# A change to a kernel

A Trainium2 kernel in raw Bass for eight cores. Each change is traced through the code before it is run; then its result is given, and at the end why.

## The inputs

From the reference program:

~~~python
D_MODEL = 1024
BATCH = 16
SEQ = 2048
DEPTH = 1
HEAD_DIM = 64
ROPE_DIM = HEAD_DIM // 4
ROPE_THETA = 500000.0
Q_BLOCK = 128
NSA_HEADS = 8
NSA_GROUPS = 2
NSA_HPG = NSA_HEADS // NSA_GROUPS
CMP_LEN = 32
CMP_STRIDE = 16
CMP_HIDDEN = 256
SLC_LEN = 64
SLC_TOPK = 8
WINDOW = 512
FORCE_BONUS = 1.0e4
DIFF_HEADS = 4
DIFF_V_DIM = 2 * HEAD_DIM
FFN_HIDDEN = ((8 * D_MODEL // 3 + 255) // 256) * 256
DEEPNORM_ALPHA = (2 * DEPTH) ** 0.25
DEEPNORM_BETA = (8 * DEPTH) ** -0.25
NEG = -1.0e30
LN_EPS = 1e-5
RMS_EPS = 1e-5
NSA_Q = NSA_HEADS * HEAD_DIM
NSA_KV = NSA_GROUPS * HEAD_DIM
DIFF_QK = DIFF_HEADS * 2 * HEAD_DIM
DIFF_V = DIFF_HEADS * DIFF_V_DIM
IN_WIDTHS = (NSA_Q, NSA_KV, NSA_KV, NSA_KV, NSA_KV, NSA_KV, NSA_KV, 3 * NSA_HEADS,
             DIFF_QK, DIFF_QK, DIFF_V, 2 * D_MODEL)
IN_IS_VALUE = (False, False, True, False, True, False, True, False, False, False, True, False)
def setup_inputs(seed: int = 0) -> dict:
    key = jax.random.key(seed)
    ks = jax.random.split(key, 20)
    D = D_MODEL
    beta = DEEPNORM_BETA
    def nrm(k, shape, scale):
        return jax.random.normal(k, shape, jnp.float32) * scale
    x = nrm(ks[0], (BATCH, SEQ, D), 1.0)
    in_keys = jax.random.split(ks[1], len(IN_WIDTHS))
    w_in = jnp.concatenate(
        [nrm(kk, (DEPTH, D, w), D ** -0.5 * (beta if is_v else 1.0))
         for kk, w, is_v in zip(in_keys, IN_WIDTHS, IN_IS_VALUE)], axis=-1)
    cmp_pe = nrm(ks[2], (DEPTH, 2, CMP_LEN, HEAD_DIM), 0.1)
    cmp_w1 = nrm(ks[3], (DEPTH, 2, CMP_LEN * HEAD_DIM, CMP_HIDDEN), (CMP_LEN * HEAD_DIM) ** -0.5)
    cmp_b1 = nrm(ks[4], (DEPTH, 2, CMP_HIDDEN), 0.01)
    cmp_w2 = nrm(ks[5], (DEPTH, 2, CMP_HIDDEN, HEAD_DIM), CMP_HIDDEN ** -0.5)
    diff_lambda = nrm(ks[6], (DEPTH, 4, HEAD_DIM), 0.1)
    diff_norm_g = 1.0 + nrm(ks[7], (DEPTH, DIFF_V_DIM), 0.01)
    w_branch_a = nrm(ks[8], (DEPTH, NSA_Q, D), NSA_Q ** -0.5 * beta)
    w_branch_b = nrm(ks[9], (DEPTH, DIFF_V, D), DIFF_V ** -0.5 * beta)
    w_o = nrm(ks[10], (DEPTH, D, D), D ** -0.5 * beta)
    ln1_g = 1.0 + nrm(ks[11], (DEPTH, D), 0.01)
    ln1_b = nrm(ks[12], (DEPTH, D), 0.01)
    w_gate_up = nrm(ks[13], (DEPTH, D, 2 * FFN_HIDDEN), D ** -0.5 * beta)
    w_down = nrm(ks[14], (DEPTH, FFN_HIDDEN, D), FFN_HIDDEN ** -0.5 * beta)
    ln2_g = 1.0 + nrm(ks[15], (DEPTH, D), 0.01)
    ln2_b = nrm(ks[16], (DEPTH, D), 0.01)
    return {"x": x, "w_in": w_in, "cmp_pe": cmp_pe, "cmp_w1": cmp_w1, "cmp_b1": cmp_b1,
            "cmp_w2": cmp_w2, "diff_lambda": diff_lambda, "diff_norm_g": diff_norm_g,
            "w_branch_a": w_branch_a, "w_branch_b": w_branch_b, "w_o": w_o,
            "ln1_g": ln1_g, "ln1_b": ln1_b, "w_gate_up": w_gate_up, "w_down": w_down,
            "ln2_g": ln2_g, "ln2_b": ln2_b}
~~~

## The kernel

This version passes the check below. Parts that the changes do not touch are left out, as marked.

~~~python
import itertools
import math
from contextlib import ExitStack
import numpy as np
import concourse.bass as bass
import concourse.mybir as mybir
from concourse.bass_utils import run_bass_kernel_spmd
F32 = mybir.dt.float32
BF16 = mybir.dt.bfloat16
AF = mybir.ActivationFunctionType
ALU = mybir.AluOpType
AX = mybir.AxisListType
SEQ = 2048
DM = 1024
NTT = 16
NQ = 4
# ... lines 17 to 37 left out
def prep_shared(inp):
# ... lines 39 to 63 left out
    w1 = np.asarray(inp["cmp_w1"], np.float32)[0]
    w1r = w1.reshape(2, 16, 128, 2, 128).transpose(0, 3, 2, 1, 4)
    out["w1"] = np.ascontiguousarray(w1r.reshape(4, 128, 16, 128))
    w2 = np.asarray(inp["cmp_w2"], np.float32)[0]
    w2k = np.concatenate([w2[0], w2[0]], axis=1)
    out["w2k"] = _kmajor(w2k)
    out["w2v"] = _kmajor(w2[1])
# ... lines 71 to 79 stand in the diff
    for n in ("ln1_g", "ln1_b", "ln2_g", "ln2_b"):
        v = np.asarray(inp[n], np.float32)[0].reshape(1, DM)
        out[n] = np.ascontiguousarray(np.broadcast_to(v, (128, DM)))
# ... lines 83 to 85 left out
def make_consts():
# ... lines 87 to 92 left out
    half = 8
# ... lines 94 to 111 left out
    cs = np.arange(127)[:, None] * 16
# ... lines 113 to 120 left out
        tt = n * 128 + np.arange(128)
# ... lines 122 to 128 left out
    c["seladdc"] = addc.reshape(128, 512)
    _CONSTS = c
    return c
IN_SHAPES = {
    "x": [NSEQ * SEQ, DM],
    "wn": [128, 8, 10 * 128], "wnv": [128, 8, 280],
# ... lines 135 to 141 stand in the diff
    "efull": [32, SEQ], "ovaug": [128, 33], "selvalid": [128, 512],
    "seladdc": [128, 512],
}
KB = 1024
# ... lines 146 to 154 stand in the diff
    "w2": "wbuf2 dwbuf2 mwbuf2", "w3": "wbuf3 dwbuf3 mwbuf3",
    "ln_g": "lng flng", "ln_b": "lnb flnb",
}
SEM_OF = {signal: sem for sem, signals in SHARED.items() for signal in signals.split()}
class Marks:
    def __init__(self, nc, es, known):
        self.nc, self.es, self.known = nc, es, known
# ... lines 162 to 168 left out
    def tick(self, name, point, by=1):
        sem, of = self.sem(name), SEM_OF.get(name, name)
        self.count[of] += by
        self.values[name, point] = self.count[of]
        return sem, by
    def land(self, name, point):
        return self.tick(name, point, 16)
    def at(self, name, point):
        return self.sem(name), self.known.get((name, point), 1)
def build_nc():
    first = bass.Bass("TRN2", target_bir_lowering=False)
# ... lines 180 to 185 left out
UNITS = [(kind, j, tg) for kind, j in [("r", 0), ("r", 1), ("c", 0), ("c", 1)] + [("q", j) for j in range(4)]
         + [("k", 0), ("k", 1)] for tg in range(4)]
FREED = {"r": ("un_v",), "q": ("un_v",), "c": ("un_v", "un_a"), "k": ("un_v", "un_a")}
NPT = 6
# ... lines 190 to 193 left out
def nsa_steps(s):
    units = [(s, g, Q) for g in range(2) for Q in range(NQ)]
    out = []
    def head_banks(u, hh):
        Q = u[2]
# ... lines 199 to 207 left out
    def add(segs, **more):
# ... lines 209 to 214 left out
    for i, u in enumerate(units):
        base = []
        for hh in range(4):
            banks = head_banks(u, hh)
            left = {kind: sum(x[0] == kind for bank in banks for x in bank) for kind in ("win", "sel")}
            full = dict(left)
# ... lines 221 to 237 left out
        ends = [n for n in range(n0, len(out)) for x in out[n]["segs"] if x[0] == "sel" and x[10]]
        out[ends[1] + 3]["yT"].append((u, 0))
        if i:
            out[n0 + 2]["yT"].append((units[i - 1], 1))
    for n, st in enumerate(out):
        st["key"] = (s, n)
# ... lines 244 to 249 stand in the diff
    jj, tg = FF_HEAD[m] if m < len(FF_HEAD) else (m // 4, m % 4)
    return jj, tg, 2 if m < 4 else (m + 1) % 3
def ff_last(half, jj):
    return FF_HEAD.index((jj, 3)) if half == 0 and jj < 3 else 4 * jj + 3
NDT = 6
def diff_steps(s):
    out = []
    ends = []
    for H in range(4):
        for Q in range(NQ):
            d = [(4 * Q + o, 128 * o) for o in range(4)]
            every = [[(kb, 0, 0, False)] for kb in range(4 * Q)]
            every += [[(*d[0], 0, True)], [(*d[1], 0, True), (*d[3], 384, True)], [(*d[2], 0, True)]]
# ... lines 263 to 274 stand in the diff
    tick, land, at = M.tick, M.land, M.at
    D = {n: nc.dram_tensor(n, shp, F32, kind="ExternalInput").ap() for n, shp in IN_SHAPES.items()}
    out_d = nc.dram_tensor("out", [NSEQ * SEQ, DM], F32, kind="ExternalOutput").ap()
    pe, act, dve, pool, sp = nc.tensor, nc.scalar, nc.vector, nc.gpsimd, nc.sync
    where = {}
    def region(name, lo, hi):
        where[name] = [BASE + int(lo * KB), BASE + int(hi * KB)]
    def place(reg, name, shape, dt):
        n = 4 if dt == F32 else 2
        for d_ in shape[1:]:
            n *= d_
        off = (where[reg][0] + 63) // 64 * 64
        assert off + n <= where[reg][1], (name, off + n - where[reg][1])
        where[reg][0] = off + n
        return nc.alloc_sbuf_tensor_at(name, shape, dt, offset=off, align_bytes=64).ap()
    ps = es.enter_context(nc.psum_tensor("ps", [128, 8, 512], F32))
    def pb(i):
        return ps[:, i, :]
# ... lines 293 to 310 left out
    xT = place("xT", "xT", [128, 8, SEQ], BF16)
# ... lines 312 to 316 left out
    YA = place("y", "YA", [128, 4, SEQ], BF16)
    YB = place("y", "YB", [128, 4, SEQ], BF16)
# ... lines 319 to 321 left out
    KE = [place("nsa", f"KE{g}", [128, SEQ], BF16) for g in range(2)]
    KW = [place("nsa", f"KW{g}", [128, SEQ], BF16) for g in range(2)]
# ... lines 324 to 330 left out
    ropes = place("rope", "ropes", [128, SEQ], F32)
    region("wbuf", 199, 207.5)
    wbuf = [place("wbuf", f"wbuf{i}", [128, 8, 128], BF16) for i in range(4)]
    region("np0", 36, 68)
    region("np1", 144, 170.5)
    w1h = [place("np0", f"w1h{i}", [128, 16, 128], BF16) for i in range(4)]
# ... lines 337 to 343 stand in the diff
    b1 = place("np1", "b1", [128, 4], F32)
    hb = [place("np1", f"hb{i}", [128, 1], F32) for i in range(4)]
    gT = place("np1", "gT", [128, 4, 2, 128], BF16)
    region("np2", 191, 199)
# ... lines 348 to 354 left out
    PT = [place("na1", f"PT{i}", [128, 1024], BF16) for i in range(NPT)]
# ... lines 356 to 366 left out
    QD = place("dif", "QD", [128, 4, SEQ], BF16)
    KD = place("dif", "KD", [128, 4, SEQ], BF16)
# ... lines 369 to 378 left out
    DT = [place("da", f"DT{i}", [128, 1024], BF16) for i in range(NDT)]
    ac = place("da", "ac", [128, 3, 387], F32)
    od = [place("da", f"od{i}", [128, 4, 128], F32) for i in range(3)]
    sqd = place("da", "sqd", [128, 4, 128], F32)
    ydb = [place("da", f"ydb{i}", [128, 4, 128], BF16) for i in range(2)]
    r8 = [place("da", f"r8{i}", [128, 9], F32) for i in range(2)]
# ... lines 385 to 390 stand in the diff
    sg0 = [place("mg", f"sg0{i}", [128, 512], BF16) for i in range(2)]
    sg1 = [place("mg", f"sg1{i}", [128, 512], BF16) for i in range(2)]
    t0_ = [place("mg", f"mt0{i}", [128, 512], F32) for i in range(2)]
    t1_ = [place("mg", f"mt1{i}", [128, 512], F32) for i in range(2)]
    region("mgw", 147, 164)
    region("mgv", 187, 195)
    WA = place("mgw", "WA", [128, 4, 1024], BF16)
    WB = place("mgw", "WB", [128, 4, 1024], BF16)
    mwbuf = [place("mgv", f"mwbuf{i}", [128, 8, 128], BF16) for i in range(4)]
# ... lines 400 to 402 left out
    h1T = place("h1", "h1T", [128, 8, SEQ], BF16)
# ... lines 404 to 412 left out
    hbf = [place("wo0", f"hbf{i}", [128, DM], BF16) for i in range(2)]
# ... lines 414 to 417 left out
    AT = place("ff0", "AT", [128, 11, SEQ], BF16)
    flng = place("ff0", "flng", [128, DM], F32)
    flnb = place("ff0", "flnb", [128, DM], F32)
    wgub = [place("ff2", f"wgub{i}", [128, 8, 256], BF16) for i in range(3)]
    WDN = place("ff1", "WDN", [128, 11, 1024], BF16)
    sgt = [place("ff3", f"sgt{i}", [128, 512], BF16) for i in range(2)]
# ... lines 424 to 429 stand in the diff
        return D["x"][s * SEQ + tt * 128:s * SEQ + (tt + 1) * 128, :]
    def out_rows(s, tt):
        return out_d[s * SEQ + tt * 128:s * SEQ + (tt + 1) * 128, :]
    def end_stage(eng, name, s, k):
        eng.drain().then_inc(*tick("end_" + name, (s, k)))
        for other in ("pe", "act", "dve", "pool", "sp"):
            if other != name:
                eng.wait_ge(*at("end_" + other, (s, k)))
    def proj(bank, w, tg, width=128):
        for k in range(8):
            mm = pe.matmul(pb(bank)[0:width, :], lhsT=w[:, k, :], rhs=xT[:, k, tg * 512:(tg + 1) * 512],
                           start=k == 0, stop=k == 7)
        return mm
# ... lines 443 to 445 left out
        sp.dma_start(out=xf[tt % 3][:], in_=x_rows(s, tt)).then_inc(*land(f"xf{tt % 3}", (s, tt)))
# ... lines 447 to 456 left out
        act.copy(out=xb[tt % 2][:], in_=xf[tt % 3][:]).then_inc(*tick("xb", (s, tt)))
    def x_keep(eng, s, tt, bank):
        eng.wait_ge(*at("xpose", (s, tt)))
        to, got = xT[:, :, tt * 128:(tt + 1) * 128], pbf(bank).rearrange("p (k t) -> p k t", k=8)
# ... lines 461 to 463 left out
            dve.tensor_copy(out=to, in_=got).then_inc(*tick("xT", (s, tt)))
    def pe_x(s):
        for tt in range(NTT):
# ... lines 467 to 471 left out
        for tt in range(NTT):
# ... lines 473 to 475 left out
        for tt in range(NTT):
# ... lines 477 to 483 left out
        for tt in range(NTT):
            x_load(s, tt)
        end_stage(sp, "sp", s, "x")
    def np_weights(s, u):
        if u >= 4:
            pool.wait_ge(*at("proj", (s, 4 * (u - 4) + 3)))
        pool.dma_start(out=wbuf[u % 4][:], in_=D["wn"][:, :, u * 128:(u + 1) * 128],
                       max_dma_last_dim=2048).then_inc(*land(f"wbuf{u % 4}", (s, u)))
# ... lines 492 to 499 left out
    def pe_np(s):
        for n in range(40):
            kind, j, tg = UNITS[n]
            if tg == 0:
                pe.wait_ge(*at(f"wbuf{n // 4 % 4}", (s, n // 4)))
            if n >= 8:
                for who in FREED[UNITS[n - 8][0]]:
                    pe.wait_ge(*at(who, (s, n - 8)))
            proj(n % 8, wbuf[n // 4 % 4], tg).then_inc(*tick("proj", (s, n)))
        for who in ("un_v", "un_a"):
            pe.wait_ge(*at(who, (s, 15)))
        pe.wait_ge(*at("pet0", s))
        pe.wait_ge(*at("pet1", s))
        for it in range(4):
            kv, hc = it // 2, it % 2
            pe.wait_ge(*at(f"w1h{it}", s))
            for who in ("un_v", "un_a"):
# ... lines 517 to 523 stand in the diff
            bk = tt % 4
            if tt < 4:
                for who in ("un_v", "un_a"):
                    pe.wait_ge(*at(who, (s, 32 + tt)))
# ... lines 528 to 533 left out
        pe.wait_ge(*at("w2k", s))
# ... lines 535 to 547 left out
        end_stage(pe, "pe", s, "np")
    def np_copies(eng, copy, who, s, n):
        kind, j, tg = UNITS[n]
        g = 0 if eng is act else 1
# ... lines 552 to 560 stand in the diff
        for n in range(40):
            kind, j, tg = UNITS[n]
            if kind == "q":
                act.wait_ge(*at("proj", (s, n)))
                act.copy(out=QU[j][:, tg * 512:(tg + 1) * 512], in_=pb(n % 8)).then_inc(*tick("un_a", (s, n)))
            elif kind != "r":
                np_copies(act, act.copy, "un_a", s, n)
        act.wait_ge(*at("vones", (s, 1)))
        for tt in range(NTT):
# ... lines 570 to 574 left out
            if 2 <= tt < 6:
                it = tt - 2
                act.wait_ge(*at("x2", (s, it, 2)))
                act.activation(out=sgm[it % 2][:], in_=x2[it % 2][:], func=AF.Sigmoid,
                               scale=2.0 * math.sqrt(2.0 / math.pi)).then_inc(*tick("sgm", (s, it)))
# ... lines 580 to 583 left out
    def dve_np(s):
# ... lines 585 to 596 left out
        for n in range(40):
            kind, j, tg = UNITS[n]
            cs = slice(tg * 512, (tg + 1) * 512)
            p_ = pb(n % 8)
# ... lines 601 to 611 left out
        def gate(it):
            dve.wait_ge(*at("sgm", (s, it)))
            dve.tensor_tensor(out=gT[:, it].rearrange("p g j -> p (g j)"), in0=xh[it][:], in1=sgm[it % 2][:],
                              op=ALU.mult).then_inc(*tick("gT", (s, it)))
        for it in range(4):
# ... lines 617 to 619 left out
        for it in range(4):
# ... lines 621 to 640 left out
        end_stage(dve, "dve", s, "np")
    def pool_np(s):
        for g in range(2):
            pool.memset(VC[g][:], 0.0)
        pool.drain().then_inc(*tick("vones", (s, 0)))
# ... lines 646 to 652 stand in the diff
        for u in range(4, 8):
            np_weights(s, u)
        for it in range(2, 4):
            pool.dma_start(out=w1h[it][:], in_=D["w1"][it], max_dma_last_dim=2048).then_inc(*land(f"w1h{it}", s))
        pool.wait_ge(*at("vones", (s, 0)))
        for g in range(2):
            pool.dma_start(out=VC[g][:, 64:97], in_=D["ovaug"], max_dma_last_dim=2048).then_inc(*land(f"ov{g}", s))
        for g in range(2):
            pool.dma_start(out=KE[g][64:96, :], in_=D["efull"], max_dma_last_dim=2048).then_inc(*land(f"ke{g}", s))
        pool.dma_start(out=wnv[:], in_=D["wnv"], max_dma_last_dim=2048).then_inc(*land("wnv", s))
# ... lines 663 to 669 left out
    def sp_np(s):
        sp.dma_start(out=ropec[:], in_=D["ropec"]).then_inc(*land("ropec", s))
        sp.dma_start(out=ropes[:], in_=D["ropes"]).then_inc(*land("ropes", s))
        sp.dma_start(out=b1[:], in_=D["b1"]).then_inc(*land("b1", s))
        sp.dma_start(out=selvalid[:].rearrange("p n j -> p (n j)"), in_=D["selvalid"]).then_inc(*land("selvalid", s))
        sp.dma_start(out=seladdc[:].rearrange("p n j -> p (n j)"), in_=D["seladdc"]).then_inc(*land("seladdc", s))
# ... lines 676 to 682 left out
        for j in range(2):
            sp.wait_ge(*at("un_v", (s, 32 + 4 * j + 3)))
            sp.wait_ge(*at("un_a", (s, 32 + 4 * j + 3)))
            for g in range(2):
                to = (KE, KW)[j][g]
# ... lines 688 to 692 left out
    def pe_na(s):
        steps = nsa_steps(s)
# ... lines 695 to 761 left out
        steps = nsa_steps(s)
        for n, st in enumerate(steps):
# ... lines 764 to 772 left out
        steps = nsa_steps(s)
# ... lines 774 to 776 left out
        for n, st in enumerate(steps):
# ... lines 778 to 795 left out
    def dve_na(s):
        steps = nsa_steps(s)
        dve.wait_ge(*at("selvalid", s))
        dve.wait_ge(*at("seladdc", s))
        turn = itertools.count()
# ... lines 801 to 843 left out
        def masks(u):
            s_, g, Q = u
            cs = slice(Q * 512, (Q + 1) * 512)
# ... lines 847 to 872 left out
        for n, st in enumerate(steps):
# ... lines 874 to 877 left out
            for kind, g, Q, hh, kb, c0, c1, off, mask, opens, closes in st["segs"]:
# ... lines 879 to 886 left out
                elif kind == "win":
                    close_win(k1)
                else:
                    close_sel(k1)
        keep_y((s, 1, 3), 1)
# ... lines 892 to 897 stand in the diff
        pool.dma_start(out=dwbuf[u % 4][:], in_=D["wd"][:, :, u * 128:(u + 1) * 128],
                       max_dma_last_dim=2048).then_inc(*land(f"dwbuf{u % 4}", (s, u)))
    def dp_taker(n):
        return "dun_v" if n < 8 or n % 2 else "dun_a"
    def pe_dp(s):
        for n in range(40):
# ... lines 904 to 907 left out
            proj(n % 8, dwbuf[n // 4 % 4], n % 4).then_inc(*tick("dproj", (s, n)))
        pe.wait_ge(*at("wdv", s))
        for tt in range(NTT):
# ... lines 911 to 919 left out
    def dp_copy(eng, copy, s, n):
        j, tg = n // 4 - 2, n % 4
        eng.wait_ge(*at("dproj", (s, n)))
        copy(out=(QD if j < 4 else KD)[:, j % 4, tg * 512:(tg + 1) * 512], in_=pb(n % 8)).then_inc(*tick(dp_taker(n), (s, n)))
# ... lines 924 to 926 left out
        for tt in range(1, NTT, 2):
# ... lines 928 to 931 left out
    def dve_dp(s):
        dve.memset(VD[:, :, :, 128:130], 1.0)
        for n in range(8):
            dve.wait_ge(*at("dproj", (s, n)))
# ... lines 936 to 939 left out
        for tt in range(0, NTT, 2):
            dve.wait_ge(*at("dprojV", (s, tt)))
            dve.tensor_copy(out=VD[:, tt, :, 0:128], in_=pb(tt % 8).rearrange("p (h e) -> p h e", h=4)).then_inc(
                *tick("vd_v", (s, tt)))
        end_stage(dve, "dve", s, "dp")
# ... lines 945 to 950 stand in the diff
            for j in range(4):
                n = 8 + 16 * i + 4 * j
                sp.wait_ge(*at("dun_a", (s, n + 2)))
                sp.wait_ge(*at("dun_v", (s, n + 3)))
                for c in range(2):
                    for r in range(2):
                        a, b = 64 * c + 8 * r, 64 * r + 8 * (2 * j + c)
                        sp.dma_start(out=to[a:a + 8, j, :], in_=dRr[i][b:b + 8, :]).then_inc(
# ... lines 959 to 961 left out
    def pe_da(s):
        steps = diff_steps(s)
        def scores(n):
            st = steps[n]
            b = 2 * (n % 2)
            if n >= 2:
                pe.wait_ge(*at("dexp", (s, n - 2)))
            H, Q = st["H"], st["Q"]
            for kb, c0, off, causal in st["segs"]:
                for c in range(2):
                    rows = slice(64 * c, 64 * c + 64)
                    mm = pe.matmul(pb(b + c)[:, off:off + 512 - c0], lhsT=KD[rows, H, kb * 128:(kb + 1) * 128],
                                   rhs=QD[rows, H, Q * 512 + c0:Q * 512 + 512], start=True, stop=True)
            mm.then_inc(*tick("dqk", (s, n)))
        def values(n):
            st = steps[n]
            f = st["f"]
            pe.wait_ge(*at("dmask" if st["masked"] else "dexp", (s, n)))
            for j, (kb, c0, off, causal) in enumerate(st["segs"]):
                for i in range(8):
                    c, qb = i // 4, i % 4
                    if 128 * qb < c0:
                        continue
                    if st["first"] and f and i % 3 == 0:
                        pe.wait_ge(*at("dfree", (s, f - 1, i // 3)))
                    p0 = 512 * c + off + 128 * qb - c0
                    mm = pe.matmul(pb(4 + i // 3)[:, i % 3 * 129:i % 3 * 129 + 129], lhsT=DT[n % NDT][:, p0:p0 + 128],
# ... lines 989 to 1010 stand in the diff
            b = 2 * (n % 2)
            act.wait_ge(*at("dqk", (s, n)))
            if n >= NDT:
                act.wait_ge(*at("dpv", (s, n - NDT)))
# ... lines 1015 to 1025 stand in the diff
        def root(f):
            pool.wait_ge(*at("dss", (s, f)))
            if f >= 3:
                pool.wait_ge(*at("dy", (s, f - 3)))
            pool.tensor_scalar(out=rst4[f % 3][:], in0=ss4[f % 2][:], scalar1=128.0 * RMS_EPS, scalar2=None,
                               op0=ALU.add).then_inc(*tick("dsa", (s, f)))
# ... lines 1032 to 1040 stand in the diff
            for kb, c0, off, causal in st["segs"]:
                p_ = DT[n % NDT][:].rearrange("p (c q) -> p c q", c=2)[:, :, off:off + 128]
                af = pool.affine_select(out=p_, in_=p_, pattern=[[0, 2], [1, 128]], compare_op=ALU.is_ge, fill=0.0,
# ... lines 1044 to 1050 stand in the diff
            i_ = f % 3
            dve.wait_ge(*at("dpv", (s, n)))
            for k in range(3):
                w = 258 if k == 2 else 387
                dve.tensor_copy(out=ac[:, k, 0:w], in_=pb(4 + k)[:, 0:w]).then_inc(*tick("dfree", (s, f, k)))
            dve.wait_ge(*at("dfree", (s, f, 2)))
            each = ac[:].rearrange("p b (g e) -> p (b g) e", e=129)
            dve.reciprocal(out=r8[f % 2][:, 0:8], in_=each[:, 0:8, 128]).then_inc(*tick("dsm", (s, f, 0)))
            dve.wait_ge(*at("dsm", (s, f, 0)))
            dve.tensor_scalar(out=l4[f % 2][:], in0=r8[f % 2][:, 4:8], scalar1=neglam[:, 0:1], scalar2=None,
                              op0=ALU.mult).then_inc(*tick("dsm", (s, f, 1)))
# ... lines 1062 to 1078 left out
        def level(f):
            dve.wait_ge(*at("dsd", (s, f)))
            if f >= 2:
                dve.wait_ge(*at("dyT", (s, f - 2)))
            dve.tensor_tensor(out=ydb[f % 2][:], in0=od[f % 3][:], in1=rst4[f % 3][:].unsqueeze(2).broadcast_to([128, 4, 128]),
                              op=ALU.mult).then_inc(*tick("dy", (s, f)))
            dve.wait_ge(*at("dy", (s, f)))
        def keep(f):
            H, Q = f // NQ, f % NQ
            dve.wait_ge(*at("dyT", (s, f)))
            dve.tensor_scalar(out=YB[:, H, Q * 512:(Q + 1) * 512], in0=pbf(7)[:, 0:512], scalar1=gcol[:, 0:1], scalar2=None,
                              op0=ALU.mult).then_inc(*tick("yb", (s, f)))
# ... lines 1091 to 1170 stand in the diff
        if tt >= 8:
# ... lines 1172 to 1177 stand in the diff
        dve.bn_stats(out=st6_[:, 0, :], in_=z[:, 0:512])
        dve.bn_stats(out=st6_[:, 1, :], in_=z[:, 512:1024]).then_inc(*tick("lnstat", (*key, 0)))
        dve.wait_ge(*at("lnstat", (*key, 0)))
        dve.bn_aggr(out=mv_[:], in_=st6_[:]).then_inc(*tick("lnstat", (*key, 1)))
    def ln_factors(mv_, rstd_, key):
        pool.wait_ge(*at("lnstat", (*key, 1)))
        pool.tensor_scalar(out=rstd_[:, 0:1], in0=mv_[:, 1:2], scalar1=LN_EPS, scalar2=None, op0=ALU.add).then_inc(
            *tick("lnr", (*key, "e")))
        pool.wait_ge(*at("lnr", (*key, "e")))
# ... lines 1187 to 1189 left out
        pool.tensor_scalar(out=rstd_[:, 1:2], in0=mv_[:, 0:1], scalar1=-1.0, scalar2=rstd_[:, 0:1], op0=ALU.mult,
                           op1=ALU.mult).then_inc(*tick("lnr", (*key, 1)))
    def ln_level(z, rstd_, key):
        act.wait_ge(*at("lnr", (*key, 1)))
        act.activation(out=z, in_=z, func=AF.Identity, bias=rstd_[:, 1:2], scale=rstd_[:, 0:1]).then_inc(*tick("lnx", key))
    def ln_gain(z, g_, key):
        pool.wait_ge(*at("lnx", key))
        pool.tensor_tensor(out=z, in0=z, in1=g_[:], op=ALU.mult).then_inc(*tick("lng_p", key))
    def ln_shift(z, b_, to, key):
        dve.wait_ge(*at("lng_p", key))
        dve.tensor_tensor(out=to, in0=z, in1=b_[:], op=ALU.add).then_inc(*tick("lnh", key))
# ... lines 1201 to 1208 stand in the diff
            for k in range(8):
                mm = pe.transpose(out=pbf(6 + i)[:, k * 128:(k + 1) * 128], in_=hbf[i][:, k * 128:(k + 1) * 128],
                                  identity=ident[:])
            mm.then_inc(*tick("hpose", (s, t_)))
        for tt in range(NTT + 2):
            if tt < NTT:
# ... lines 1215 to 1224 stand in the diff
                    for kc in range(8):
                        mm = pe.matmul(pb(b + hf), lhsT=MT[:, kc, tt * 128:(tt + 1) * 128],
                                       rhs=WO[:, kc, hf * 512:(hf + 1) * 512], start=kc == 0, stop=kc == 7)
                mm.then_inc(*tick("wo", (s, tt)))
# ... lines 1229 to 1234 left out
    def act_wo(s):
        for tt in range(NTT + 3):
            key = (s, "wo", tt)
            if 2 <= tt < NTT + 2:
                t_ = tt - 2
# ... lines 1240 to 1247 left out
            if tt >= 3:
                t_ = tt - 3
# ... lines 1250 to 1255 left out
        for tt in range(NTT + 2):
# ... lines 1257 to 1274 left out
        for tt in range(NTT + 1):
# ... lines 1276 to 1281 left out
        sp.dma_start(out=lnb[:], in_=D["ln1_b"]).then_inc(*land("lnb", s))
        for tt in range(8, NTT):
# ... lines 1284 to 1286 left out
    def ff_weights(s, j):
# ... lines 1288 to 1290 left out
        pool.dma_start(out=wgub[j % 3][:], in_=D["wgu"][:, :, j * 256:(j + 1) * 256],
                       max_dma_last_dim=2048).then_inc(*land(f"wgub{j % 3}", (s, j)))
    def pe_ff_tile(s, half, m):
        jj, tg, pair = ff_tile(half, m)
        j, b, cs = 11 * half + jj, 2 * pair, slice(tg * 512, (tg + 1) * 512)
        before = {1: 0, 2: 1, 3: 2, 4: 3}.get(m, m - 3) if half == 0 else m - 3
# ... lines 1297 to 1321 left out
        for half in range(2):
# ... lines 1323 to 1351 left out
        for half in range(2):
            for m in range(0 if half else len(FF_AFTER) + 1, 44):
                act_ff_tile(s, half, m)
        for tt in range(NTT + 2):
# ... lines 1356 to 1366 left out
        jj, tg, pair = ff_tile(half, m)
# ... lines 1368 to 1374 left out
        for half in range(2):
# ... lines 1376 to 1393 left out
        for tt in (NTT - 2, NTT - 1):
            ln_shift(z(tt), flnb, z(tt), (s, "ff", tt))
        end_stage(dve, "dve", s, "ff")
    def pool_ff(s):
        for half in range(2):
            for jj in range(11):
                if half or jj >= 3:
                    ff_weights(s, 11 * half + jj)
                if jj == 2:
# ... lines 1403 to 1407 left out
                    for j2 in range(11):
                        pool.dma_start(out=WDN[:, j2, :], in_=D["wdn"][:, 11 * half + j2, :],
                                       max_dma_last_dim=2048).then_inc(*land("wdn", (s, half, j2)))
# ... lines 1411 to 1415 left out
        for tt in range(NTT + 1):
# ... lines 1417 to 1423 left out
        sp.dma_start(out=flng[:], in_=D["ln2_g"]).then_inc(*land("flng", s))
        sp.dma_start(out=flnb[:], in_=D["ln2_b"]).then_inc(*land("flnb", s))
        for tt in range(NTT):
# ... lines 1427 to 1439 left out
    def pe_program():
# ... lines 1441 to 1443 left out
        for s in range(NSEQ):
            if s == 0:
                pe_x(s)
# ... lines 1447 to 1454 stand in the diff
        act.wait_ge(*at("lam", 1))
        act.activation(out=e12[:], in_=s12[:], func=AF.Exp).then_inc(*tick("lam_e", 0))
# ... lines 1457 to 1509 left out
        sp.dma_start(out=dl[:], in_=D["dl"]).then_inc(*land("dl", 0))
        sp.dma_start(out=ng[:], in_=D["ng"]).then_inc(*land("ng", 0))
# ... lines 1512 to 1543 left out
~~~

## The check

Each version is built for the chip and then run in the instruction-level simulator with its race detector on. The run must end, and the outputs must be finite and agree with the reference within bounds. A version can fail by a data race, a semaphore race, a deadlock, NaN or inf, wrong values, a read of memory that it has not written, or a refusal by the build. The simulator fills memory that was never written with NaN and refuses most reads of bytes that still belong to an earlier tile. The race detector takes semaphore waits and drains, with what follows from them, as order. Queue order serves between TensorE's matmuls and transposes, except in the row-tile case below; on another engine it does not order a compute instruction's write after an earlier compute instruction's read, whatever the distance. It also counts as data races, when nothing orders them, two engines on one PSUM bank and 32-partition quadrant, reads included; two matmuls from different row tiles of one tiling mode into one bank and quadrant; and two Pool instructions in which different Q7 cores both read or both write the same 16 partitions, the cores being counted from each operand's start partition. A wait on an engine's compute instruction covers its earlier compute instructions. Most reads of SBUF or PSUM bytes last written under another tensor's name are refused, padding included.

## Change 1, to the kernel above

~~~diff
--- before.py
+++ after.py
@@ -71,9 +71,8 @@
     b1 = np.asarray(inp["cmp_b1"], np.float32)[0]
     out["b1"] = np.ascontiguousarray(b1.reshape(2, 2, 128).transpose(2, 0, 1).reshape(128, 4))
     pe = np.asarray(inp["cmp_pe"], np.float32)[0]
-    pet = pe.transpose(2, 0, 1)
-    after = np.concatenate([pet[:, :, 1:], pet[:, :, :1]], axis=2)
-    out["pet"] = np.ascontiguousarray(np.concatenate([pet, after], axis=0).reshape(128, 64))
+    pet = pe.reshape(2, 2, 8, 2, 64).transpose(3, 4, 0, 2, 1)
+    out["pet"] = np.ascontiguousarray(pet.reshape(128, 32))
     dl = np.asarray(inp["diff_lambda"], np.float32)[0].reshape(1, 256)
     out["dl"] = np.ascontiguousarray(np.broadcast_to(dl, (128, 256)))
     out["ng"] = np.ascontiguousarray(np.asarray(inp["diff_norm_g"], np.float32)[0].reshape(128, 1))
@@ -135,7 +134,7 @@
     "wd": [128, 8, 10 * 128], "wdv": [128, 8, 512], "wgm": [128, 8, 2048],
     "wa": [128, 4, 1024], "wb": [128, 4, 1024], "wo": [128, 8, 1024],
     "wgu": [128, 8, NHC * 256], "wdn": [128, NHC, 1024],
-    "w1": [4, 128, 16, 128], "w2k": [128, 2, 128], "w2v": [128, 2, 64], "b1": [128, 4], "pet": [128, 64],
+    "w1": [4, 128, 16, 128], "w2k": [128, 2, 128], "w2v": [128, 2, 64], "b1": [128, 4], "pet": [128, 32],
     "dl": [128, 256], "ng": [128, 1],
     "ln1_g": [128, DM], "ln1_b": [128, DM], "ln2_g": [128, DM], "ln2_b": [128, DM],
     "ident": [128, 128], "ones": [128, 128], "ropec": [128, SEQ], "ropes": [128, SEQ], "tri": [128, 256],
@@ -146,9 +145,9 @@
 BASE = 16512
 SHARED = {
     "npp": "proj projV cmp1 cmp2", "nap": "nqk npv selT yT",
-    "dpp": "dproj dprojV", "dap": "dqk dpv dyT", "mgp": "gm0 gm1 bra brb", "wop": "wo hpose",
+    "dpp": "dproj dprojV", "dap": "dqk dpv dyT gate", "mgp": "gm0 gm1 bra brb", "wop": "wo hpose",
     "ffp": "ffg ffu dn", "npa": "un_a gt xh sgm",
-    "daa": "dexp", "dap_p": "dmask dsa dsd", "lnp": "lnr lng_p", "mga": "sg0 sg1", "woa": "hbf h1T lnsq lnx",
+    "daa": "dexp gth", "dap_p": "dmask dsa dsd gfix", "lnp": "lnr lng_p", "mga": "sg0 sg1", "woa": "hbf h1T lnsq lnx",
     "npv": "un_v nrot hb x2 gT", "nav": "nsm cev wev sev nsel maskv ybf ya",
     "dpa": "dun_a vd_a", "dpv": "dun_v drot vd_v", "dav": "dsm dfree dss dy yb", "mgv": "mt0 mt1 mtd", "lnv": "zt lnstat lnh z2 AT",
     "xf0": "xf0 xz0", "xf1": "xf1 xz1", "xf2": "xf2 xz2", "w0": "wbuf0 dwbuf0 mwbuf0", "w1": "wbuf1 dwbuf1 mwbuf1",
@@ -244,6 +243,7 @@
     return out
 FF_HEAD = [(0, 0), (1, 0), (0, 1), (1, 1), (0, 2), (1, 2), (2, 0), (2, 1), (2, 2), (0, 3), (1, 3), (2, 3)]
 FF_AFTER = [8, 9, 12, 13, 16, 17]
+EARLY = [(3, 0), (3, 1), (0, 0), (0, 1), (1, 0), (1, 1), (2, 0), (2, 1)]
 def ff_tile(half, m):
     if half:
         return m // 4, m % 4, m % 3
@@ -263,12 +263,23 @@
             for i, segs in enumerate(every):
                 out.append({"segs": segs, "H": H, "Q": Q, "f": H * NQ + Q, "first": i == 0, "last": i == len(every) - 1,
                             "masked": segs[0][3], "width": max(off + 512 - c0 for kb, c0, off, m in segs),
-                            "rms": None, "level": None, "turn": None})
+                            "rms": None, "level": None})
             ends.append(len(out) - 1)
     for f, m in enumerate(ends[:-1]):
         out[m + 8]["rms"] = f
         out[m + 6]["level"] = f
-        out[m + 8]["turn"] = f
+    todo, u, before = list(enumerate(ends[:-1])), 0, None
+    for n, st in enumerate(out):
+        if n % 3 == 0:
+            slot = None
+            if todo and n >= todo[0][1] + 8:
+                slot = "turn", todo.pop(0)[0]
+            elif u < 32:
+                slot, u = ("gate", u), u + 1
+            if slot:
+                held, before = before, slot
+        st["slot"], st["held"], st["part"] = slot, held, n % 3
+    assert u == 32 and not todo
     return out
 def emit(nc, es, known):
     M = Marks(nc, es, known)
@@ -337,7 +348,7 @@
     Rr = [place("np0", f"Rr{i}", [128, SEQ], BF16) for i in range(2)]
     tmpA = [place("np0", f"tmpA{i}", [128, 512], F32) for i in range(2)]
     tmpB = [place("np0", f"tmpB{i}", [128, 512], F32) for i in range(2)]
-    KC2 = [place("np1", f"KC2{i}", [128, 2, SEQ + 32], BF16) for i in range(2)]
+    KC2 = [place("np1", f"KC2{i}", [128, 2, 8, 130], BF16) for i in range(2)]
     wnv = place("np1", "wnv", [128, 8, 280], BF16)
     w2k = place("np1", "w2k", [128, 2, 128], BF16)
     w2v = place("np1", "w2v", [128, 2, 64], BF16)
@@ -385,6 +396,9 @@
     l4 = [place("da", f"l4{i}", [128, 4], F32) for i in range(2)]
     ss4 = [place("da", f"ss4{i}", [128, 4], F32) for i in range(2)]
     rst4 = [place("da", f"rst4{i}", [128, 4], F32) for i in range(3)]
+    region("gx", 195, 207.5)
+    gx = [place("gx", f"gx{i}", [128, SEQ], BF16) for i in range(2)]
+    gth = [place("gx", f"gth{i}", [128, 512], F32) for i in range(2)]
     region("MT", 68, 100)
     MT = place("MT", "MT", [128, 8, SEQ], BF16)
     region("mg", 100, 117)
@@ -424,6 +438,8 @@
     fst6 = [place("ff3", f"fst6{i}", [128, 2, 6], F32) for i in range(2)]
     fmv = [place("ff3", f"fmv{i}", [128, 2], F32) for i in range(4)]
     frstd = [place("ff3", f"frstd{i}", [128, 2], F32) for i in range(4)]
+    def early(t):
+        return gx[t][:] if t < 2 else (QD, KD)[t % 2][:, t // 2 - 1, :]
     def z(tt):
         return z2acc[:, (tt + 3) % NTT, :]
     def x_rows(s, tt):
@@ -517,7 +533,7 @@
                 pe.wait_ge(*at(who, (s, 36 + it)))
             for l in range(16):
                 mm = pe.matmul(pb(4 + it)[:, 0:258].rearrange("p (g j) -> p g j", g=2), lhsT=w1h[it][:, l, :],
-                               rhs=KC2[kv][:, :, 2 * l:2 * l + 16 * 128 + 1:16], start=l == 0, stop=l == 15)
+                               rhs=KC2[kv][:, :, l % 8, l // 8:l // 8 + 129], start=l == 0, stop=l == 15)
             mm.then_inc(*tick("cmp1", (s, it)))
         pe.wait_ge(*at("wnv", s))
         for tt in range(NTT):
@@ -552,9 +568,10 @@
         rows, p_, t0 = slice(64 * g, 64 * g + 64), pb(n % 8), tg * 512
         eng.wait_ge(*at("proj", (s, n)))
         if kind == "c":
-            first = 1 if tg == 0 else 0
-            copy(out=KC2[j][0:64, g, t0:t0 + 512], in_=p_[rows, :])
-            copy(out=KC2[j][64:128, g, t0 + first - 1:t0 + 511], in_=p_[rows, first:512]).then_inc(*tick(who, (s, n)))
+            each = p_[rows, :].rearrange("p (c q two) -> p q two c", q=8, two=2)
+            to = KC2[j][:, g, :, 32 * tg:32 * tg + 32]
+            copy(out=to[0:64], in_=each[:, :, 0, :])
+            copy(out=to[64:128], in_=each[:, :, 1, :]).then_inc(*tick(who, (s, n)))
         else:
             copy(out=(KE, KW)[j][g][0:64, t0:t0 + 512], in_=p_[rows, :]).then_inc(*tick(who, (s, n)))
     def act_np(s):
@@ -646,7 +663,8 @@
         pool.memset(VSW[:, :, :, 64:66], 1.0).then_inc(*tick("vones", (s, 1)))
         for kv in range(2):
             for g in range(2):
-                pool.dma_start(out=KC2[kv][:, g, SEQ:SEQ + 32], in_=D["pet"][:, 32 * kv:32 * kv + 32],
+                pool.dma_start(out=KC2[kv][:, g, :, 128:130],
+                               in_=D["pet"][:, 16 * kv:16 * kv + 16].rearrange("p (q c) -> p q c", q=8),
                                max_dma_last_dim=2048).then_inc(*land(f"pet{kv}", (s, g) if g == 0 else s))
         for it in range(2):
             pool.dma_start(out=w1h[it][:], in_=D["w1"][it], max_dma_last_dim=2048).then_inc(*land(f"w1h{it}", s))
@@ -892,6 +910,11 @@
         end_stage(dve, "dve", s, "na")
     def sp_na(s):
         end_stage(sp, "sp", s, "na")
+    def gate_weights(s, t):
+        m, half = EARLY[t] if t < 8 else (t // 2, t % 2)
+        c0 = (8 * half + m) * 128
+        pool.dma_start(out=mwbuf[t % 4][:], in_=D["wgm"][:, :, c0:c0 + 128], max_dma_last_dim=2048).then_inc(
+            *land(f"mwbuf{t % 4}", (s, t)))
     def dp_weights(s, u):
         if u >= 4:
             pool.wait_ge(*at("dproj", (s, 4 * (u - 4) + 3)))
@@ -945,6 +968,9 @@
     def pool_dp(s):
         for u in range(4, 10):
             dp_weights(s, u)
+        pool.wait_ge(*at("dun_v", (s, 7)))
+        for t in range(2):
+            gate_weights(s, t)
         end_stage(pool, "pool", s, "dp")
     def sp_dp(s):
         for i, to in enumerate((QD, KD)):
@@ -989,22 +1015,43 @@
                                    rhs=VD[:, kb, st["H"], 0:129], start=st["first"] and i % 3 == 0,
                                    stop=kb == 4 * st["Q"] + qb, skip_group_check=True)
             mm.then_inc(*tick("dpv", (s, n)))
+        def gate(st):
+            u, part = st["slot"][1], st["part"]
+            t, tg = u // 4, u % 4
+            if part == 0:
+                if tg == 0:
+                    pe.wait_ge(*at(f"mwbuf{t % 4}", (s, t)))
+                seventh(st)
+            for k in range(3 * part, min(3 * part + 3, 8)):
+                mm = pe.matmul(pb(7), lhsT=mwbuf[t % 4][:, k, :], rhs=xT[:, k, tg * 512:(tg + 1) * 512], start=k == 0,
+                               stop=k == 7)
+            if part == 2:
+                mm.then_inc(*tick("gate", (s, u)))
+        def seventh(st):
+            if st["held"]:
+                kind, i = st["held"]
+                pe.wait_ge(*at("yb" if kind == "turn" else "gth", (s, i)))
         def turn(f):
             pe.wait_ge(*at("dy", (s, f)))
-            if f:
-                pe.wait_ge(*at("yb", (s, f - 1)))
             for qb in range(4):
                 mm = pe.transpose(out=pbf(7)[:, qb * 128:(qb + 1) * 128], in_=ydb[f % 2][:, qb, :], identity=ident[:])
             mm.then_inc(*tick("dyT", (s, f)))
         for n in range(len(steps) + 3):
+            kind = None
             if n < len(steps):
                 scores(n)
+                st = steps[n]
+                kind = st["slot"][0] if st["slot"] else None
+                if kind == "turn" and st["part"] == 0:
+                    seventh(st)
+                    turn(st["slot"][1])
+                if kind == "gate" and st["part"] == 2:
+                    gate(st)
             if n >= 3:
-                if steps[n - 3]["turn"] is not None:
-                    turn(steps[n - 3]["turn"])
                 values(n - 3)
-        turn(15)
-        end_stage(pe, "pe", s, "da")
+            if kind == "gate" and st["part"] < 2:
+                gate(st)
+        return turn
     def act_da(s):
         steps = diff_steps(s)
         for n, st in enumerate(steps):
@@ -1015,11 +1062,18 @@
             w = st["width"]
             act.activation(out=DT[n % NDT][:].rearrange("p (c q) -> p c q", c=2)[:, :, 0:w], in_=ps[:, b:b + 2, 0:w],
                            func=AF.Exp, scale=0.125).then_inc(*tick("dexp", (s, n)))
-        end_stage(act, "act", s, "da")
+            if st["part"] == 2 and st["slot"] and st["slot"][0] == "gate":
+                u = st["slot"][1]
+                act.wait_ge(*at("gate", (s, u)))
+                if u >= 2:
+                    act.wait_ge(*at("gfix", (s, u - 2)))
+                act.activation(out=gth[u % 2][:], in_=pb(7), func=AF.Tanh, scale=0.5).then_inc(*tick("gth", (s, u)))
     def pool_da(s):
         steps = diff_steps(s)
-        mg_weights(s, 0)
-        mg_weights(s, 1)
+        for t in range(2, 4):
+            gate_weights(s, t)
+        pool.dma_start(out=WA[:], in_=D["wa"], max_dma_last_dim=2048).then_inc(*land("wa", s))
+        pool.dma_start(out=WB[:], in_=D["wb"], max_dma_last_dim=2048).then_inc(*land("wb", s))
         for hf in range(2):
             pool.dma_start(out=WO[:, :, hf * 512:(hf + 1) * 512], in_=D["wo"][:, :, hf * 512:(hf + 1) * 512],
                            max_dma_last_dim=2048).then_inc(*land(f"wo{hf}", s))
@@ -1032,9 +1086,20 @@
             pool.wait_ge(*at("dsa", (s, f)))
             pool.tensor_tensor(out=rst4[f % 3][:], in0=rst4[f % 3][:], in1=mhalf[:], op=ALU.pow).then_inc(
                 *tick("dsd", (s, f)))
+        def gate(u):
+            t, tg = u // 4, u % 4
+            if t >= 2 and u % 8 == 0:
+                pool.wait_ge(*at("dqk", (s, 36 * (t // 2) - 1)))
+            pool.wait_ge(*at("gth", (s, u)))
+            pool.tensor_scalar(out=early(t)[:, tg * 512:(tg + 1) * 512], in0=gth[u % 2][:], scalar1=0.5, scalar2=0.5,
+                               op0=ALU.mult, op1=ALU.add).then_inc(*tick("gfix", (s, u)))
+            if tg == 3:
+                gate_weights(s, t + 4)
         for n, st in enumerate(steps):
             if st["rms"] is not None:
                 root(st["rms"])
+            if n and steps[n - 1]["part"] == 2 and steps[n - 1]["slot"] and steps[n - 1]["slot"][0] == "gate":
+                gate(steps[n - 1]["slot"][1])
             if not st["masked"]:
                 continue
             pool.wait_ge(*at("dexp", (s, n)))
@@ -1044,7 +1109,8 @@
                                         base=0, channel_multiplier=-1)
             af.then_inc(*tick("dmask", (s, n)))
         root(15)
-        end_stage(pool, "pool", s, "da")
+        if steps[-1]["slot"] and steps[-1]["slot"][0] == "gate":
+            gate(steps[-1]["slot"][1])
     def dve_da(s):
         steps = diff_steps(s)
         def close(f, n):
@@ -1091,80 +1157,86 @@
         for n, st in enumerate(steps):
             if st["level"] is not None:
                 level(st["level"])
-            if st["turn"] is not None:
-                keep(st["turn"])
+            if st["part"] == 0 and st["slot"] and st["slot"][0] == "turn":
+                keep(st["slot"][1])
             if st["last"]:
                 close(st["f"], n)
         level(15)
         keep(15)
-        end_stage(dve, "dve", s, "da")
     def sp_da(s):
         sp.dma_start(out=lng[:], in_=D["ln1_g"]).then_inc(*land("lng", s))
-        end_stage(sp, "sp", s, "da")
-    def mg_weights(s, m):
-        for half in range(2):
-            u = 2 * m + half
-            if u >= 4:
-                pool.wait_ge(*at("gm1" if half else "gm0", (s, 4 * (m - 2) + 3)))
-            c0 = (8 * half + m) * 128
-            pool.dma_start(out=mwbuf[u % 4][:], in_=D["wgm"][:, :, c0:c0 + 128], max_dma_last_dim=2048).then_inc(
-                *land(f"mwbuf{u % 4}", (s, u)))
-        pool.dma_start(out=WA[:, :, m * 128:(m + 1) * 128], in_=D["wa"][:, :, m * 128:(m + 1) * 128],
-                       max_dma_last_dim=2048).then_inc(*land(f"mwbuf{2 * m % 4}", (s, "wab", m)))
-        pool.dma_start(out=WB[:, :, m * 128:(m + 1) * 128], in_=D["wb"][:, :, m * 128:(m + 1) * 128],
-                       max_dma_last_dim=2048).then_inc(*land(f"mwbuf{(2 * m + 1) % 4}", (s, "wab", m)))
-    def pe_mg(s):
-        for m in range(8):
+    def pe_mg(s, turn):
+        pe.wait_ge(*at("wa", s))
+        pe.wait_ge(*at("wb", s))
+        for p in range(16):
+            i, tg = p // 4, p % 4
+            cs = slice(tg * 512, (tg + 1) * 512)
+            ready, full = 2 * p, 2 * p + 1
             for half in range(2):
-                pe.wait_ge(*at(f"mwbuf{(2 * m + half) % 4}", (s, "wab", m)))
-            for tg in range(NQ):
-                n = 4 * m + tg
-                cs = slice(tg * 512, (tg + 1) * 512)
-                b = 4 * (n % 2)
-                if n >= 2:
-                    pe.wait_ge(*at("sg0", (s, n - 2)))
-                proj(b, mwbuf[2 * m % 4], tg).then_inc(*tick("gm0", (s, n)))
-                if n >= 2:
-                    pe.wait_ge(*at("sg1", (s, n - 2)))
-                proj(b + 1, mwbuf[(2 * m + 1) % 4], tg).then_inc(*tick("gm1", (s, n)))
-                if n >= 2:
+                t = 8 + 2 * i + half
+                if tg == 0:
+                    pe.wait_ge(*at(f"mwbuf{t % 4}", (s, t)))
+                if p == 0:
+                    pe.wait_ge(*at("dexp", (s, 143)))
+                else:
+                    pe.wait_ge(*at(f"sg{half}", (s, full - 2)))
+                proj(half, mwbuf[t % 4], tg).then_inc(*tick(f"gm{half}", (s, full)))
+            for n, m, b in ((ready, i, 4), (full, i + 4, 2)):
+                if p:
                     pe.wait_ge(*at("mt0", (s, n - 2)))
+                elif n == ready:
+                    pe.wait_ge(*at("dfree", (s, 15, 2)))
                 for kc in range(4):
-                    mm = pe.matmul(pb(b + 2), lhsT=WA[:, kc, m * 128:(m + 1) * 128], rhs=YA[:, kc, cs], start=kc == 0,
+                    mm = pe.matmul(pb(b), lhsT=WA[:, kc, m * 128:(m + 1) * 128], rhs=YA[:, kc, cs], start=kc == 0,
                                    stop=kc == 3)
                 mm.then_inc(*tick("bra", (s, n)))
-                if n >= 2:
+                if p:
                     pe.wait_ge(*at("mt1", (s, n - 2)))
+                if i == 0:
+                    pe.wait_ge(*at("yb", (s, 12 + tg)))
                 for kc in range(4):
-                    mm = pe.matmul(pb(b + 3), lhsT=WB[:, kc, m * 128:(m + 1) * 128], rhs=YB[:, kc, cs], start=kc == 0,
+                    mm = pe.matmul(pb(b + 1), lhsT=WB[:, kc, m * 128:(m + 1) * 128], rhs=YB[:, kc, cs], start=kc == 0,
                                    stop=kc == 3)
                 mm.then_inc(*tick("brb", (s, n)))
+            if p == 0:
+                pe.wait_ge(*at("gth", (s, 31)))
+                turn(15)
     def act_mg(s):
-        for n in range(32):
-            i, b = n % 2, 4 * (n % 2)
+        for n in range(1, 32, 2):
+            i = n // 2 % 2
             act.wait_ge(*at("gm0", (s, n)))
-            if n >= 2:
-                act.wait_ge(*at("mt1", (s, n - 2)))
-            act.activation(out=sg0[i][:], in_=pb(b), func=AF.Sigmoid).then_inc(*tick("sg0", (s, n)))
+            if n >= 4:
+                act.wait_ge(*at("mt1", (s, n - 4)))
+            act.activation(out=sg0[i][:], in_=pb(0), func=AF.Sigmoid).then_inc(*tick("sg0", (s, n)))
             act.wait_ge(*at("gm1", (s, n)))
-            act.activation(out=sg1[i][:], in_=pb(b + 1), func=AF.Sigmoid).then_inc(*tick("sg1", (s, n)))
+            act.activation(out=sg1[i][:], in_=pb(1), func=AF.Sigmoid).then_inc(*tick("sg1", (s, n)))
     def dve_mg(s):
         for n in range(32):
-            m, tg, i, b = n // 4, n % 4, n % 2, 4 * (n % 2)
+            p, i = n // 2, n % 2
+            m, tg, b = p // 4 + 4 * i, p % 4, 2 if i else 4
             cs = slice(tg * 512, (tg + 1) * 512)
-            dve.wait_ge(*at("sg0", (s, n)))
+            if i:
+                gates = [sg0[p % 2][:], sg1[p % 2][:]]
+                dve.wait_ge(*at("sg0", (s, n)))
+            else:
+                t = EARLY.index((m, 0))
+                gates = [early(t)[:, cs], early(t + 1)[:, cs]]
+                dve.wait_ge(*at("gfix", (s, 4 * t + 7)))
             dve.wait_ge(*at("bra", (s, n)))
             if n >= 2:
                 dve.wait_ge(*at("mtd", (s, n - 2)))
-            dve.tensor_tensor(out=t0_[i][:], in0=pb(b + 2), in1=sg0[i][:], op=ALU.mult).then_inc(*tick("mt0", (s, n)))
-            dve.wait_ge(*at("sg1", (s, n)))
+            dve.tensor_tensor(out=t0_[i][:], in0=pb(b), in1=gates[0], op=ALU.mult).then_inc(*tick("mt0", (s, n)))
+            if i:
+                dve.wait_ge(*at("sg1", (s, n)))
             dve.wait_ge(*at("brb", (s, n)))
-            dve.tensor_tensor(out=t1_[i][:], in0=pb(b + 3), in1=sg1[i][:], op=ALU.mult).then_inc(*tick("mt1", (s, n)))
+            dve.tensor_tensor(out=t1_[i][:], in0=pb(b + 1), in1=gates[1], op=ALU.mult).then_inc(*tick("mt1", (s, n)))
             dve.wait_ge(*at("mt1", (s, n)))
             dve.tensor_tensor(out=MT[:, m, cs], in0=t0_[i][:], in1=t1_[i][:], op=ALU.add).then_inc(*tick("mtd", (s, n)))
     def pool_mg(s):
-        for m in range(2, 8):
-            mg_weights(s, m)
+        for t in range(12, 16):
+            pool.wait_ge(*at(f"gm{t % 2}", (s, 8 * (t // 2 - 6) + 7)))
+            gate_weights(s, t)
+        pool.wait_ge(*at("mt1", (s, 30)))
         for j in range(3):
             ff_weights(s, j)
     def z_load(s, tt):
@@ -1172,6 +1244,7 @@
             sp.wait_ge(*at("zt", (s, tt - 8)))
         sp.dma_start(out=z(tt), in_=x_rows(s, tt)).then_inc(*land(f"xz{tt % 8}", (s, tt)))
     def sp_mg(s):
+        sp.wait_ge(*at("yb", (s, 15)))
         for tt in range(8):
             z_load(s, tt)
     def ln_stats(z, st6_, mv_, key):
@@ -1201,8 +1274,6 @@
     def pe_wo(s):
         def turn(t_):
             i = t_ % 2
-            if t_ == 0:
-                pe.wait_ge(*at("mt1", (s, 31)))
             pe.wait_ge(*at("hbf", (s, t_)))
             if t_ >= 2:
                 pe.wait_ge(*at("h1T", (s, t_ - 2)))
@@ -1215,10 +1286,10 @@
                 b = 2 * (tt % 2)
                 if tt >= 2:
                     pe.wait_ge(*at("zt", (s, tt - 2)))
-                elif tt == 0:
-                    pe.wait_ge(*at("mt1", (s, 30)))
+                else:
+                    pe.wait_ge(*at("mt1" if tt else "sg1", (s, 31)))
                 if tt % 4 == 0:
-                    pe.wait_ge(*at("mtd", (s, 28 + tt // 4)))
+                    pe.wait_ge(*at("mtd", (s, 25 + tt // 2)))
                 for hf in range(2):
                     if tt == 0:
                         pe.wait_ge(*at(f"wo{hf}", s))
@@ -1447,8 +1518,7 @@
             pe_np(s)
             pe_na(s)
             pe_dp(s)
-            pe_da(s)
-            pe_mg(s)
+            pe_mg(s, pe_da(s))
             pe_wo(s)
             pe_ff(s)
     def act_program():
~~~

### Trace

1. Diff, hunk by hunk.
   - `pet` becomes [128, 32]; `KC2` becomes [128, 2, 8, 130] (even/odd tokens by row half). The `cmp1` rhs, `np_copies` and the pet DMA follow.
   - `SHARED`: `gate` joins `dap`, `gth` joins `daa`, `gfix` joins `dap_p`. `mwbuf0..3` stay with `dwbuf0..3` on `w0..w3`.
   - `EARLY`; `diff_steps` gains `slot`, `held`, `part`. Region `gx` 195–207.5 holds `gx0,1` and `gth0,1`; `early(t)` reuses rows of QD and KD.
   - `gate_weights`; `pool_dp` issues t=0,1 before its `end_stage`.
   - `pe_da`, `act_da`, `pool_da`, `dve_da`, `sp_da`: gate work in bank 7, and the `da` barrier removed.
   - `pe_mg`, `act_mg`, `dve_mg`, `pool_mg`, `sp_mg`, `pe_wo` rewritten for two tiles per trip.

2. KC2 contents. Token 16c+2q+two goes to row half `two`, column [q, c]. Tap l of block j needs token pair 16j+2l, so q = l%8 and c = j + l//8. The slice `l // 8:l // 8 + 129` reaches c=128 for l=0 and c=129 for l=15, the last of 130. `np_copies` writes c = 32tg..32tg+31, so 0..127 over four tg. The DMA fills 128:130. Nothing unwritten is read.

3. pet order. `reshape(2, 2, 8, 2, 64).transpose(3, 4, 0, 2, 1)` gives rows (two, d) and columns 16kv + 2q + c, which `"p (q c) -> p q c"` reads back. At j=128 and l=9 the read is q=1, c=129, that is position 18. This agrees with the old column SEQ+2l. Both operands of each copy are [64, 8, 32]. KC2 shrinks, so space is no concern.

4. Slots in `diff_steps`. A head has 3+7+11+15 = 36 steps, 144 in all, hence 48 slots for 15 turns and 32 gates. Ends are 2, 9, 20, 35, 38, ...; turns fall in slots 4, 6, 10, 15, 16, 18, 22, and so on. By count u=8 is slot 11 (n=33..35), u=16 slot 23 (69..71), u=24 slot 35 (105..107), u=31 slot 45, and the last turn (f=14) slot 46.

5. Can Pool deadlock on `at("dqk", (s, 36 * (t // 2) - 1))`? For u=8 it waits for dqk 35, and PE issues `scores(35)` before part 2 of that gate. For u=16 and u=24 the waits are 71 and 107, again issued first. The same wait ends all score reads of that head's QD and KD rows, so overwriting them is ordered.

6. Bank 7. `seventh` waits for the previous holder's `yb` or `gth`. In the tail, `turn(15)` waits for gth 31 and dy 15. `keep(14)` runs at step 138, before `level(15)` in DVE, so dy 15 covers its read. `gth[u % 2]` is guarded by gfix u-2.

7. `pe_mg` banks. At p=0 the wait for dexp 143 frees banks 0–3, and dfree (15, 2) frees 4 and 5. Later trips use sg of full-2 and mt0/mt1 of n-2, which share the same bank pair. `dve_mg` at m=0 takes t=2 and waits gfix 15, the last quarter of t=3. In `pe_wo`, 25 + tt//2 gives 25, 27, 29, 31, the full tiles of tg 0..3.

8. mwbuf rotation in `da` and `mg`. t+4 is issued after gth 4t+3, by which time PE has waited for t's landing and used the slot. t=12 waits gm0 7 and t=14 waits gm0 15, the last uses of t=8 and t=10. The increments of successive loads are separated here.

9. The first loads are different. `pool_dp` now reads: `for u in range(4, 10): dp_weights(s, u)`, then `pool.wait_ge(*at("dun_v", (s, 7)))`, then `gate_weights` for t=0,1. u=8 lands on `dwbuf0` and t=0 on `mwbuf0`. Both are semaphore `w0` through `SHARED`. u=9 and t=1 likewise share `w1`.

10. Does anything make u=8 and u=9 land, and their waits pass, before t=0 and t=1 go out? u=8 is issued after dproj 19 and u=9 after dproj 23. The added wait is for dun_v 7, which concerns unit 7 only. PE needs u=8 for unit 32 and u=9 for unit 36, well after dproj 23. Pool does not wait for dproj 32 or 36, nor for the loads themselves. The printed `dwbuf[n // 4 % 4]` fixes that use; the PE wait stands among unprinted lines.

11. With numbers relative to the start of dp in this pass: `w0` gains 16, 32, 48 for u=0, 4, 8, then 64 for t=0. PE's wait for u=8 is at 48. With u=8 and t=0 both in flight, the step from 32 to 48 can be made up of increments from both. The same holds for `w1`: u=1, 5, 9 give 48 and t=1 adds 16, and t=1 is issued only one gate load after u=9. The Trainium skill's page on DMA describes this case: each of 16 engines posts its own +1, so two DMAs in flight on one semaphore can satisfy a wait before the first has fully landed. The page also states that two DMAs on the same queue are not ordered.

12. Does an older line excuse it? The removed `mg_weights` also put two loads on one semaphore, but its only wait was for the last total (`"wab"`), which needs every increment; and it ran in `pool_da`, after the `dp` barrier. The older dwbuf rotation issues u only after dproj of u-4, hence after the preceding wait passed. The hoisted loads keep neither protection.

13. Remaining places. `gx` ends at 207 of 207.5, and its writes come after the `dp` barrier. The tenants of bytes 187–191 during `dp`, and the exact `da` and `dif` regions behind the removed barrier, are left out, so no finding rests on them.

14. Weighing. The compression rewrite, gate schedule and bank handoffs trace clean. The fault is the shared `w0`/`w1` between the last `dwbuf` loads and the hoisted `mwbuf` loads. The program order leaves it open on every run, and it is met in the first sequence's `dp` stage. Wrong values would be only its consequence. A semaphore race is the forecast.

Verdict before the run: it fails with a semaphore race (chance of passing: 12 in 100).

### Result

The version failed with a semaphore race.

~~~text
SemaphoreRace: PE (I-4386) waits for semaphore $111 s_w0 >= 96, which can be met by Pool (I-30219) (incremented it to 96) and also by Pool (I-30223) (incremented it to 112): on hardware the wait may pass after either.
~~~

## Trying a fix

Steps 9 to 11 found it: `s_w0` >= 96 is PE's wait for u=8 (48 from np plus 48), and the load to 112 is t=0. Each hoisted load must follow PE's passed wait; `dproj` 32 and 36 prove that for `w0` and `w1`, without another semaphore.

~~~diff
--- before.py
+++ after.py
@@ -971,4 +971,5 @@
         pool.wait_ge(*at("dun_v", (s, 7)))
         for t in range(2):
+            pool.wait_ge(*at("dproj", (s, 32 + 4 * t)))
             gate_weights(s, t)
         end_stage(pool, "pool", s, "dp")
~~~

PE ticks `dproj` 32 after its wait for u=8 and `dproj` 36 after its wait for u=9, so the increments of t=0 and t=1 come after those waits. No deadlock shows: u=4 to u=9 are already issued, and no printed dp unit needs a later Pool instruction. No space or total changes. The remaining risk is a fault hidden behind this one, chiefly in the unprinted regions where the `da` barrier was removed. Chance of passing: 77 in 100.

The patched version passed the check.

The pass confirms that the added waits order the hoisted loads well enough for the check; the patched version was not run on a chip. The patch cures the fault. It gives up the overlap of loads t=0 and t=1 with the matmuls up to units 32 and 36. That PE's waits for u=8 and u=9 stand before those ticks rests on lines of `pe_dp` that are left out. The reasoning before the run said that each hoisted load "must follow PE's passed wait"; that is one sufficient order, and an order after the increments that PE's wait counts would also serve. The message named only `s_w0`, so the wait for `dproj` 36, on the `w1` side, rests on the code and was not tested alone. The printed lines show no other place to mend.

## Why change 1 failed

The deciding rule is the message's: increments that a wait did not count must not be able to meet it. An uncounted increment is safe when it is ordered after the wait, or after the increments that the wait counted. The added `dproj` waits supply the first order. Before the change, `mg_weights` first ran in `pool_da`, behind the `dp` stage end, where Pool waited for PE's drain. On a chip, each of the sixteen engines posts its own +1, as the Trainium skill's DMA page says, so PE could be fed stale weights (not run).

The trace in hindsight. The cause was reached: step 11 decided it, and its relative wait of 48 agrees with the message once the 48 left by `wbuf0` is added. Step 12 is false where it says of `mg_weights` that "it ran in `pool_da`": only m=0 and 1 ran there, and m=2 to 7 ran in `pool_mg`. Both come after the `dp` barrier, so the conclusion holds. Step 10 is false where it says that `dun_v` 7 "concerns unit 7 only": a wait on an engine's compute instruction covers its earlier compute instructions, so it covers DVE's units 0 to 7. It still orders nothing for units 32 and 36, so the finding holds. Step 10 also rested partly on PE's unprinted wait; the message shows a PE wait at 96. Step 13's "bytes 187–191" are KiB, since `region` multiplies its bounds by `KB`. Its doubt about left-out regions is not settled by this failure; the patched version's pass means the check raised nothing there.

To carry over. When a DMA load is moved ahead of a stage barrier, list every load that raises its semaphore, shared names included. Check that the moved load is ordered after the wait for each earlier load, or after all the increments that this wait counts.
